# A change to a kernel

A Trainium2 kernel in raw Bass. Each change is traced through the code before it is run; then its result is given, and at the end why.

## The inputs

From the reference program:

~~~python
D_MODEL = 1024
BATCH = 1
SEQ = 512
DEPTH = 1
N_GROUPS = 4
GROUP_WIDTH = D_MODEL // N_GROUPS
HEAD_DIM = 64
GROUP_HEADS = GROUP_WIDTH // HEAD_DIM
CONV_CH = GROUP_WIDTH
CONV_WIDTH = 3
NSA_HEADS = GROUP_HEADS
CMP_LEN = 32
CMP_STRIDE = 16
SLC_LEN = 64
N_SLC = 16
WINDOW = 512
CMP_HIDDEN = GROUP_WIDTH
MLA_HEADS = GROUP_HEADS
Q_LORA = 3 * GROUP_WIDTH // 4
KV_LORA = GROUP_WIDTH // 2
NOPE_DIM = HEAD_DIM
ROPE_DIM = HEAD_DIM // 2
V_DIM = HEAD_DIM
ROPE_THETA = 10000.0
SB_HEADS = GROUP_HEADS
N_BUCKETS = 32
MAX_DISTANCE = 128
D_FF = 4 * D_MODEL
Q_BLOCK = 128
EPS = 1e-6
A_SIZES = [CONV_CH] * 3
NSA_SIZES = [NSA_HEADS * HEAD_DIM] + [HEAD_DIM] * 6 + [3 * NSA_HEADS]
MLA_SIZES = [Q_LORA, KV_LORA, ROPE_DIM]
SB_SIZES = [SB_HEADS * HEAD_DIM] * 3
IN_SIZES = A_SIZES + NSA_SIZES + MLA_SIZES + SB_SIZES
IN_COLS = sum(IN_SIZES)
f32 = jnp.float32
MEM_LEN = 256
HG_HEADS = 4
HG_KEY_DIM = 128
HG_VAL_DIM = 128
HG_KW = HG_HEADS * HG_KEY_DIM
HG_CHUNK = 64
def setup_inputs(seed=0):
    out = dict(first_inputs(seed))
    for name, value in second_inputs(seed + 1).items():
        if name != "x":
            out[name + "_2"] = value
    return out
def setup_inputs(seed=0):
    import zlib
    import numpy as np
    out = dict(_drawn_inputs(seed))
    spreads = {}
    factors = {'conv_b': 6.658,
     'nsa_q_norm': 8.0,
     'nsa_k_norm': 8.0,
     'mla_q_a_norm': 7.111,
     'mla_kv_norm': 5.164,
     'mla_q_norm': 7.855,
     'mla_k_norm': 7.165,
     'out_norm_w': 3.592,
     'norm2_w': 3.543,
     'norm_mix_2': 8.0,
     'lower_bounds_2': 8.0,
     'hg_norm_2': 8.0,
     'attn_sink_2': 8.0,
     'norm_mem_2': 8.0,
     'norm_mem_kv_2': 8.0,
     'norm_ffn_2': 20.468,
     'conv_b_2': 56.433,
     'final_norm_2': 8.039}
    for name, (base, spread) in spreads.items():
        noise = np.random.default_rng([zlib.crc32(name.encode()), seed]).standard_normal(out[name].shape)
        drawn = base * np.exp(spread * noise) if base else spread * noise
        out[name] = __import__('jax').numpy.asarray(drawn.astype(out[name].dtype))
    for name, factor in factors.items():
        out[name] = (out[name] * factor).astype(out[name].dtype)
    return out
~~~

## The kernel

This version passes the check below. Parts that the changes do not touch are left out, as marked.

~~~python
import math
from contextlib import ExitStack
import numpy as np
import concourse.bass as bass
from concourse import mybir
ALU = mybir.AluOpType
ACT = mybir.ActivationFunctionType
AX_X = mybir.AxisListType.X
F32 = mybir.dt.float32
F32R = mybir.dt.float32r
I32 = mybir.dt.int32
U32 = mybir.dt.uint32
P = 128
S = 512
D = 1024
TT = S // P
KT = D // P
# ... lines 18 to 22 left out
PAIRS = 2
PART = 1024
N_CMP = 31
STRIP = 640
FWD = 992
# ... lines 28 to 32 left out
def make_consts():
    parts = {}
# ... lines 35 to 38 left out
    row, col = np.arange(P)[:, None], np.arange(P)[None, :]
# ... lines 40 to 75 left out
    at, where = 0, {}
# ... lines 77 to 93 left out
def two_blocks(nc, A, out):
    consts, where, _ = make_consts()
    ctx = ExitStack()
    with ctx:
        def sb(name, cols, dt=F32):
            return ctx.enter_context(nc.sbuf_tensor(name, [P, cols], dt))
        def sem(name):
            return ctx.enter_context(nc.semaphore(name))
        SHARED = where["suffix"][0]
# ... lines 103 to 108 left out
        for names in (b1_names, b2_names):
            at = SHARED
# ... lines 111 to 120 left out
        col_at, at = {}, 0
# ... lines 122 to 124 left out
        def col(name, i=0, rows=slice(0, P)):
            return col_sb[rows, col_at[name] + i:col_at[name] + i + 1]
# ... lines 127 to 138 left out
        sq = sb("sq", 4 * S)
# ... lines 140 to 153 left out
        def ar(i, n=1):
            return arena[:, i * S:(i + n) * S]
        bank = [ctx.enter_context(nc.psum_tensor(f"bank{i}", [P, S], F32)) for i in range(8)]
        ident, ones, blk64 = const("ident"), const("ones"), const("blk64")
# ... lines 158 to 194 left out
        nrm_rb = sem("nrm_rb")
# ... lines 196 to 228 left out
        def link(eng, who, ins):
            own[who][0] += 1
            ins.then_inc(own[who][1], 1)
            eng.wait_ge(own[who][1], own[who][0])
# ... lines 233 to 240 left out
        def wide(name, w, c0, r0=0, cols=256):
# ... lines 242 to 300 left out
        def part_list(i):
# ... lines 302 to 306 left out
            for cols, c0, src, *base in loads[i]:
                k, c = src.shape[1], src.shape[2]
                at = base[0] if base else 0
# ... lines 310 to 487 left out
        def taken(eng, name):
            n = tile_at[name]
            who = tiles[n][1]
            eng.wait_ge(taken_act if who == "act" else taken_dve, count(who, n + 1))
# ... lines 492 to 495 left out
        def filled(eng, name):
            eng.wait_ge(tile_filled, tile_at[name] + 1)
            return bank[bank_at[name]]
# ... lines 499 to 501 left out
        def raw_part(name):
            load_name, c0, cols, _ = w_parts[w_part_at[name]]
            if cols == D:
                return slot(load_name)[:, c0:c0 + D].rearrange("p (k c) -> p k c", c=P)
# ... lines 506 to 510 left out
        def part(buf, name):
# ... lines 512 to 514 left out
            at = (pair_at[name] % PAIRS) * PART
            return buf[:, at:at + KT * cols].rearrange("p (k c) -> p k c", c=cols)
        next_part = {"act": 0, "pool": 0, "dve": w_part_at["wo0"]}
        def round_weights(eng, upto):
            while next_part["act"] <= w_part_at[upto]:
# ... lines 520 to 522 left out
                if name not in LAST_PARTS and pair_at[name] >= PAIRS:
# ... lines 524 to 526 left out
                    else:
                        filled(eng, last)
# ... lines 529 to 531 left out
        def ahead(eng, name):
            i = min(w_part_at[name] + PAIRS, *(w_part_at[e] for e in PHASE_ENDS if w_part_at[e] >= w_part_at[name]))\
                if name not in PHASE_ENDS else w_part_at[name]
            round_weights(eng, part_names[i])
# ... lines 536 to 538 left out
        def split_on_dve(eng, upto):
            while next_part["dve"] <= upto:
# ... lines 541 to 543 left out
                if name == "wo0":
# ... lines 545 to 557 left out
        SZ = 10
        CQ, MQ, MK = 10, 12, 16
        SQT, SKT, CKV = 20, 22, 24
# ... lines 561 to 575 left out
        yt = (ar(AB), ar(AB + 1), ar(AQ), ar(AQ + 1), ar(KS2), ar(KW2), ar(SQT), ar(SQT + 1)).__getitem__
# ... lines 577 to 579 left out
        norms, norm_at = [], {}
        def add_norm(name, src, lhs, rows, width, n, outs):
            norm_at[name] = len(norms)
            norms.append((src, lhs, rows, width, n, outs))
        lo, hi = slice(0, 64), slice(64, P)
        add_norm("cq", [ar(CQ), ar(CQ + 1)[lo]], [ones, ones[lo]], P, S, 192, [
            (ar(CQ), ar(CQ), col("qa"), (0, P)), (ar(CQ + 1)[lo], ar(CQ + 1)[lo], col("qa", 1, lo), (0, 64))])
        add_norm("ckv", [ar(CKV)], [ones], P, S, P, [(ar(CKV), ar(CKV), col("kvn"), (0, P))])
        add_norm("kskw", [ar(KSKW)], [blk64], P, S, 64, [
            (ar(KS2)[lo], ar(KSKW)[lo], col("kn12", 0, lo), (0, 64)),
# ... lines 590 to 611 stand in the diff
            if u >= 2:
                eng.wait_ge(nrm_ss, u - 1)
            for i, a in enumerate(src):
                r0 = a.shape[0]
                last = nc.scalar.activation(sq[0:r0, (2 * (u % 2) + i) * S:(2 * (u % 2) + i) * S + w], a, ACT.Square)
            last.then_inc(nrm_sq, 1)
        def norm_sums(eng, name):
            u = norm_at[name]
# ... lines 620 to 630 stand in the diff
            u = norm_at[name]
            _, _, rows, w, n, _ = norms[u]
            eng.wait_ge(nrm_ss, u + 1)
# ... lines 634 to 640 stand in the diff
            u = norm_at[name]
            _, _, _, w, _, outs = norms[u]
            eng.wait_ge(nrm_rb, u + 1)
            for o, a, gain, (r0, r1) in outs:
                last = nc.vector.scalar_tensor_tensor(o, a, gain, rb[r0:r1, (u % 2) * S:(u % 2) * S + w],
                                                      ALU.mult, ALU.mult)
            last.then_inc(nrm_out, 1)
        def normed(eng, name):
            eng.wait_ge(nrm_out, norm_at[name] + 1)
# ... lines 650 to 666 left out
        def big_square(eng, name, k):
# ... lines 668 to 672 left out
            nc.scalar.activation(sq[:, (n % 2) * S:(n % 2) * S + w], src(k), ACT.Square).then_inc(big_sq, 1)
        def square_sum(eng, k):
            eng.wait_ge(big_sq, k + 1)
            nc.tensor.matmul(bank[BIG_BANK][:, :], ones, tile(sq, k % 2), start=k == 0, stop=k == 7).then_inc(big_add, 1)
        def in_factor(eng):
            eng.wait_ge(big_add, 8)
            link(eng, "act", nc.scalar.activation(in_rb[:, :], bank[BIG_BANK][:, :], ACT.Ln, bias=eps_col, scale=1.0 / D))
            nc.scalar.activation(in_rb[:, :], in_rb[:, :], ACT.Exp, scale=-0.5).then_inc(big_rb, 1)
        def big_sum(eng, name):
            b = big_at[name]
            w = bigs[b][3]
            for k in range(8):
                n = 8 * b + k
                eng.wait_ge(big_sq, n + 1)
                s_k = sq[:, (n % 2) * S:(n % 2) * S + w]
# ... lines 688 to 694 left out
        def big_total(eng, name):
# ... lines 696 to 698 left out
            nc.tensor.matmul(bank[BIG_BANK][:, 0:w], ones, acc[:, 0:w], start=True, stop=True).then_inc(big_ss, 1)
        def big_factor(eng, name):
# ... lines 701 to 703 left out
            link(eng, "act", nc.scalar.activation(rb[:, 0:w], bank[BIG_BANK][:, 0:w], ACT.Ln, bias=eps_col,
                                                  scale=1.0 / D))
            nc.scalar.activation(rb[:, 0:w], rb[:, 0:w], ACT.Exp, scale=-0.5).then_inc(big_rb, 1)
        def big_apply(eng, name):
# ... lines 708 to 710 left out
            for k in range(8):
                nc.vector.scalar_tensor_tensor(dst(k), src(k), col(gain, k), rb[:, 0:w], ALU.mult, ALU.mult)\
                    .then_inc(big_out, 1)
        def mix_whole(eng, k):
            nc.vector.scalar_tensor_tensor(ar(12 + k), xt(k), col("nmix", k), rb[:, 0:S], ALU.mult, ALU.mult)\
# ... lines 716 to 724 left out
        def gained_high(eng, name, k, last_tile=None):
# ... lines 726 to 728 left out
            nc.scalar.activation(nt(k)[0], src(k), ACT.Copy, scale=col(gain, k)).then_inc(big_high, 1)
        def gained_low(eng, name, k):
# ... lines 731 to 733 left out
            nc.vector.scalar_tensor_tensor(low, src(k), col(gain, k), high.bitcast(F32), ALU.mult, ALU.subtract)\
                .then_inc(big_out, 1)
        LAST_TILES = ("wo7", "up31", "va", "mx7", "memo7", "u2_21")
        def nt_free(eng, name, k):
            if k == KT - 1:
                filled(eng, name)
# ... lines 740 to 760 left out
        def part_round(eng, name):
            src, (high, _) = splits[split_src_at[name]]
            nc.scalar.activation(high, src, ACT.Copy).then_inc(part_high, 1)
        def part_rest(eng, name):
            src, (high, low) = splits[split_src_at[name]]
            eng.wait_ge(part_high, split_src_at[name] + 1)
            nc.vector.tensor_tensor(low, src, high.bitcast(F32), ALU.subtract).then_inc(part_out, 1)
        def in_parts(eng, name):
            eng.wait_ge(part_out, split_src_at[name] + 1)
        def round_hidden(eng, name, parts, n, before, up, ready=None, then=None):
# ... lines 771 to 988 left out
        def attend_pe(eng, u0, u1, ahead_by=3, between=None):
# ... lines 990 to 1000 left out
        def attend_act(eng, u0, u1, pair_end, between=None):
# ... lines 1002 to 1014 left out
        def attend_dve_early(eng, u0, u1, between=None):
# ... lines 1016 to 1027 left out
        def attend_dve(eng, u0, u1, between=None):
# ... lines 1029 to 1045 left out
        ST_AT = [0, 512, 896, 1152]
        def stick(h, kt, which):
            at = (SZ * S) + (h % 2) * 2560 + which * 1280 + ST_AT[kt]
            return arena[:, at:at + ST_W[kt]]
        def stick_scores(eng, h, between=None):
# ... lines 1051 to 1080 left out
        def stick_logs(eng, h):
            for kt in range(TT):
# ... lines 1083 to 1091 left out
                nc.scalar.activation(s, s, ACT.Ln, bias=one_col).then_inc(sb_l, 1)
# ... lines 1093 to 1111 left out
        def take_stick(eng, hp):
            eng.wait_ge(sb_o, 2 * hp + 2)
            nc.scalar.activation(yt(6 + hp), bank[OUT_BANK[hp]][:, :], ACT.Copy).then_inc(head_out, 1)
# ... lines 1115 to 1189 left out
        def rec_log(eng, g):
            eng.wait_ge(floor_out, g + 1)
            nc.scalar.activation(G_SUM[g % 2], G_SUM[g % 2], ACT.Ln).then_inc(log_out, 1)
# ... lines 1193 to 1220 left out
        def rec_end_mul(eng, g):
            eng.wait_ge(end_exp, g + 1)
            q, h = G_QUERY[g % 2], g // 2
            at = P - 1 if g % 2 == 0 else 0
# ... lines 1225 to 1292 left out
        def level_scores(eng, g, i):
            at = 8 * g + i
# ... lines 1295 to 1298 left out
            if at >= 2:
                eng.wait_ge(level_out, at - 1)
            for c in range(TT):
                cs = slice(c * P, (c + 1) * P)
                keys, qs = (G_X[(LEVELS * g + i - 1) % N_X],) * 2 if i else (G_KEY[g % 2], ar(QH + g // 2))
                last = nc.tensor.matmul(bank[at % 2][:, cs], keys[:, cs], qs[:, cs], start=True, stop=True)
            last.then_inc(level_mm, 1)
        def level_keep(eng, g, i):
            at = 8 * g + i
            eng.wait_ge(level_mm, at + 1)
            dst = G_SCORE[g % 2].rearrange("p (c t) -> p c t", t=P)
            src = bank[at % 2][:, :].rearrange("p (c t) -> p c t", t=P)
# ... lines 1311 to 1314 left out
            else:
                eng.wait_ge(level_out, at)
# ... lines 1317 to 1319 left out
        def rec_values(eng, h):
# ... lines 1321 to 1324 left out
            for c in range(TT):
# ... lines 1326 to 1329 left out
                    if i >= 0:
                        terms.append((G_STATE[d][:, i * P:(i + 1) * P], G_QUERY[d][:, cs]))
                for n, (a, b) in enumerate(terms):
# ... lines 1333 to 1339 stand in the diff
        mem_sq = sem("mem_sq")
        mem_sum = sem("mem_sum")
        mem_factor = sem("mem_factor")
        mem_normed = sem("mem_normed")
        mem_stored = sem("mem_stored")
        mem_back = sem("mem_back")
        STICK_TURN_AT = (5, 9)
        MEM_KEY_AT = [13 + 8 * i // 5 for i in range(32)]
        def mem_t(k):
            return nt_high[:, 2 * D + 256 * k:2 * D + 256 * (k + 1)]
        def mem_raw_pair(i):
# ... lines 1351 to 1355 left out
        x_tok = ar(16, 8).rearrange("p (t d) -> p t d", d=D)
# ... lines 1357 to 1386 left out
        by_tile("onw", A["out_norm_w"][0])
# ... lines 1388 to 1428 left out
        def _(eng):
# ... lines 1430 to 1458 left out
                    nc.gpsimd.tensor_copy(a, mem_square(0))
                if k < 7:
                    link(eng, "pool", ins)
            ins.then_inc(mem_sum, 1)
# ... lines 1463 to 1470 stand in the diff
            eng.dma_start(const_sb[:, SHARED:SHARED + b2_cols],
                          A["consts"][:, SHARED + b1_cols:SHARED + b1_cols + b2_cols]).then_inc(const2_in, 16)
            eng.dma_start(pos_i.bitcast(I32), A["positions_2"].to_broadcast([P, S])).then_inc(pos_in, 16)
# ... lines 1474 to 1477 left out
            for g in range(8):
                for n in range(LEVELS):
                    level_sub(eng, g, n)
# ... lines 1481 to 1487 stand in the diff
            big_sum(eng, "ffn2")
            big_sum(eng, "fin")
        @block.tensor
        def _(eng):
# ... lines 1492 to 1510 left out
            def features(name, rows=P, big=None, parts=None, ks=range(KT)):
                if 0 in ks:
                    open_tile(eng, name)
                    eng.wait_ge(w_split, w_part_at[name] + 1)
                b = bank[bank_at[name]]
                high, low = part(w_high, name), part(w_low, name)
                for k in ks:
                    if big:
                        big_ready(eng, big, k)
                    if parts:
                        in_parts(eng, f"{parts}{k}")
                    if name == "qr0":
                        eng.wait_ge(mix_low, k + 1)
                    a_high, a_low = nt(k)
                    passes = ((high, a_high), (high, a_low), (low, a_high))
                    for n, (w, a) in enumerate(passes):
                        last = nc.tensor.matmul(b[0:rows, :], w[:, k, 0:rows], a, start=k == 0 and n == 0,
                                                stop=k == KT - 1 and n == 2)
                    if name in LAST_TILES and k < KT - 1:
                        last.then_inc(nt_read, 1)
                if KT - 1 in ks:
                    last.then_inc(tile_filled, 1)
# ... lines 1533 to 1548 left out
            def down(name, hidden_name, parts, n):
                banks = [open_tile(eng, f"{name}{m}") if m < 4 else bank[m] for m in range(KT)]
                def step(k, m):
                    (a_high, a_low), w = nt(k % 8), [part(x, f"{parts}{k}")[:, m, :] for x in (w_high, w_low)]
# ... lines 1553 to 1556 left out
                for k in range(n):
                    in_parts(eng, f"{hidden_name}{k}")
                    eng.wait_ge(w_split, w_part_at[f"{parts}{k}"] + 1)
# ... lines 1560 to 1566 left out
            def bias_tables(h, kind):
# ... lines 1568 to 1570 left out
                y0, w, rows = {"strip": (0, STRIP // 2, P), "fwd": (STRIP, FWD // 2, N_CMP)}[kind]
                for i in range(2):
                    b = open_tile(eng, f"{kind}{h}{i}")
                    nc.tensor.matmul(b[0:rows, 0:w], rel_rep[:, h, 0:rows], hot_sb[:, y0 + i * w:y0 + (i + 1) * w],
# ... lines 1575 to 1577 left out
            def latent_queries(h):
                if h == 0:
                    slot_ready(eng, "small")
                    normed(eng, "cq")
                b = open_tile(eng, f"mq{h}")
# ... lines 1583 to 1585 left out
            def latent_keys(h):
                if h == 0:
                    normed(eng, "ckv")
# ... lines 1589 to 1602 left out
            def turn_query(h):
                taken(eng, f"mq{h}")
# ... lines 1605 to 1607 left out
            def turn_memory():
                slot_ready(eng, "mem")
                mem_tok = slot("mem").rearrange("p (t d) -> p t d", d=D)
# ... lines 1611 to 1616 left out
            def features_and_compress(name, kv, half):
# ... lines 1618 to 1623 left out
                for k in range(KT):
                    features(name, ks=(k,))
# ... lines 1626 to 1633 left out
            features("cq0", big="in1")
# ... lines 1635 to 1637 left out
            features("cq1", 108)
# ... lines 1639 to 1644 left out
            features("ckv")
# ... lines 1646 to 1652 left out
            norm_sums(eng, "cq")
            features("nv")
            bias_tables(1, "fwd")
            norm_sums(eng, "ckv")
            features("kcvc")
            bias_tables(2, "strip")
            turn_tokens(eng, "nvt", "nv", ar(MK))
            features("kskw")
# ... lines 1661 to 1663 left out
            features("n_q0")
# ... lines 1665 to 1667 left out
            norm_sums(eng, "kskw")
            features("n_q1")
# ... lines 1670 to 1673 left out
            norm_sums(eng, "q0")
            features("a_c0")
# ... lines 1676 to 1678 left out
            norm_sums(eng, "q1")
            features("a_c1")
            turn_memory()
            turn_query(1)
            norm_sums(eng, "mk0")
            features("a_u0")
            turn_query(2)
            norm_sums(eng, "mk1")
            features("a_u1")
# ... lines 1688 to 1690 left out
            nc.tensor.matmul(b[:, 0:256], ones, acc[:, 0:256], start=True, stop=True).then_inc(tile_filled, 1)
            norm_sums(eng, "mk2")
            features_and_compress("a_b0", 0, 0)
            norm_sums(eng, "mk3")
            features_and_compress("a_b1", 0, 1)
            norm_sums(eng, "mq0")
            features("s_q0")
            norm_sums(eng, "mq1")
            features_and_compress("s_q1", 1, 0)
            norm_sums(eng, "mq2")
            b = open_tile(eng, "kc")
            eng.wait_ge(hid_out, 1)
            for m in range(2):
                last = nc.tensor.matmul(b[0:64, 0:N_CMP], cw2[:, m, :], hidden[:, m, 0:N_CMP], start=m == 0,
# ... lines 1705 to 1710 stand in the diff
            b = open_tile(eng, "vc")
            eng.wait_ge(hid_out, 2)
            for m in range(2):
                last = nc.tensor.matmul(b[0:N_CMP, 0:64], hidden[:, 2 + m, 0:N_CMP], cw2[:, 2 + m, :], start=m == 0,
# ... lines 1715 to 1720 left out
            normed(eng, "kc")
            def mem_pair(eng, u):
                is_key = u < 32
                name = f"memk{u // 4}" if is_key else f"memv{u // 8 - 4}"
# ... lines 1725 to 1732 left out
                for k in (k0, k0 + 1):
                    if is_key:
                        at = k * 256 + (u // 4 % 2) * P
                        ins = nc.tensor.matmul(b[:, 0:256], sl[:, at:at + P], mem_t(k), start=k == 0, stop=k == KT - 1)
# ... lines 1737 to 1742 left out
            def mem_key_pair(eng, u):
                if u < 8:
                    features(f"s_v{u // 4}", ks=range(2 * (u % 4), 2 * (u % 4) + 2))
# ... lines 1746 to 1753 left out
            for h in range(4):
                if h + 1 < 4:
                    stick_scores(eng, h + 1, lambda eng, kt: mem_pair(eng, 32 + 8 * h + kt))
                stick_sums(eng, h, lambda eng, kt: mem_pair(eng, 36 + 8 * h + kt - (4 if h == 3 else 0)))
# ... lines 1758 to 1768 stand in the diff
                    big_total(eng, "ffn1")
            down("dn", "h", "wd", 32)
            for h in range(4):
                features(f"qa{h}", big="mix" if h == 0 else None)
                if h == 0:
                    big_total(eng, "mix")
            features("ka")
            features("va")
            eng.wait_ge(const2_in, 16)
            for i in range(5):
                features(f"qr{i}" if i < 4 else "z0")
# ... lines 1780 to 1787 left out
            def half_tile(eng, u):
# ... lines 1789 to 1797 left out
                for late in range(2):
                    name = gqa_tile(u, late)
                    if name:
                        features(name, ks=range(4 * late, 4 * late + 4))
# ... lines 1802 to 1804 left out
            def att_branch(m, k):
# ... lines 1806 to 1808 left out
                at = 256 * k + (m % 2) * P
                ins = nc.tensor.matmul(bank[bank_at[f"att{m}"]][:, :], slot(f"ba{m // 2}")[:, at:at + P], ar(QA + k),
# ... lines 1811 to 1813 left out
            for g in range(8):
                for i in range(8):
# ... lines 1816 to 1820 left out
                    features(f"{('ga', 'gr')[i // 4]}{g}", ks=range(2 * (i % 4), 2 * (i % 4) + 2))
# ... lines 1822 to 1826 left out
            for h in range(4):
                norm_sums(eng, f"r{h}")
            taken(eng, "att7")
            eng.wait_ge(rec_gated, 4)
            for m in range(8):
# ... lines 1832 to 1835 left out
                for k in range(4):
                    at = 512 * k + (m % 4) * P
                    last = nc.tensor.matmul(b[:, :], sl[:, at:at + P], ar(QH + k), start=k == 0, stop=k == 3)
                last.then_inc(tile_filled, 1)
            for m in range(8):
                features(f"mx{m}", parts="g" if m == 0 else None)
            for m in range(8):
                features(f"memq{m}", big="mem" if m == 0 else None)
# ... lines 1844 to 1849 left out
            for m in range(8):
                features(f"memo{m}", parts="o" if m == 0 else None)
            for i in range(11):
                for n in ("g2_", "u2_"):
                    for j in range(2):
                        features(f"{n}{2 * i + j}", big="ffn2" if (i, n, j) == (0, "g2_", 0) else None)
# ... lines 1856 to 1867 left out
        def _(eng):
            nc.scalar.preload_act_table_set("natural_log_exp_and_others")
            def take(name, dst, rows=P, w=S, func=ACT.Copy, scale=1.0, bias=0.0):
                b = filled(eng, name)
                nc.scalar.activation(dst, b[0:rows, 0:w], func, scale=scale, bias=bias).then_inc(taken_act, 1)
# ... lines 1873 to 1885 left out
            ahead(eng, "cq0")
            ahead(eng, "cq1")
            taken(eng, "cq1")
            norm_squares(eng, "cq")
            ahead(eng, "ckv")
            taken(eng, "ckv")
            norm_squares(eng, "ckv")
            take("gates", gates, P, 48, ACT.Exp, -1.0)
            norm_factor(eng, "cq")
            ahead(eng, "nv")
            norm_factor(eng, "ckv")
            ahead(eng, "kcvc")
            ahead(eng, "kskw")
            taken(eng, "kskw")
            norm_squares(eng, "kskw")
            for h in (0, 1):
                take(f"mq{h}", ar(MQ + h)[0:96], 96)
            ahead(eng, "n_q0")
            taken(eng, "n_q0")
            norm_squares(eng, "q0")
            for h in (2, 3):
                take(f"mq{h}", ar(MQ + h)[0:96], 96)
            norm_factor(eng, "kskw")
            ahead(eng, "n_q1")
            taken(eng, "n_q1")
            norm_squares(eng, "q1")
            for h in range(4):
                take(f"mk{h}", ar(MK + h)[0:64], 64)
            norm_factor(eng, "q0")
            ahead(eng, "a_c0")
            norm_factor(eng, "q1")
            eng.wait_ge(rope_out, 1)
            norm_squares(eng, "mk0")
            ahead(eng, "a_c1")
            normed(eng, "kskw")
            for i in range(4):
                take(f"m{i}", mem_raw_pair(i))
            norm_squares(eng, "mk1")
            norm_factor(eng, "mk0")
# ... lines 1925 to 1927 left out
            ahead(eng, "a_u0")
            norm_squares(eng, "mk2")
            norm_factor(eng, "mk1")
            ahead(eng, "a_u1")
            take("memss", mem_rb, w=256, func=ACT.Ln, scale=1.0 / D, bias=eps_col)
            taken(eng, "memss")
            nc.scalar.activation(mem_rb, mem_rb, ACT.Exp, scale=-0.5).then_inc(mem_factor, 1)
            norm_squares(eng, "mk3")
            norm_factor(eng, "mk2")
            ahead(eng, "a_b0")
            eng.wait_ge(rope_out, 5)
            norm_squares(eng, "mq0")
            norm_factor(eng, "mk3")
            def hidden_exp(kv):
                b = filled(eng, f"hid{kv}")
                if kv:
                    eng.wait_ge(hid_out, 1)
                nc.scalar.activation(hid_e[:, :, 0:N_CMP], b[:, 0:64].rearrange("p (a n) -> p a n", n=32)[:, :, 0:N_CMP],
                                     ACT.Exp, scale=-1.0).then_inc(hid_exp, 1)
            ahead(eng, "a_b1")
            hidden_exp(0)
            norm_squares(eng, "mq1")
            norm_factor(eng, "mq0")
            ahead(eng, "s_q0")
# ... lines 1952 to 1964 stand in the diff
            def take_mem_k(eng, u):
                if u - 2 in MEM_KEY_AT[3::4]:
                    m = MEM_KEY_AT[3::4].index(u - 2)
                    take(f"memk{m}", mem_k1[:, 256 * m:256 * (m + 1)], w=256)
            attend_act(eng, 0, N_B1, pair_end_b1, take_mem_k)
            take_mem_k(eng, N_B1)
            stick_logs(eng, 0)
            for h in range(4):
# ... lines 1973 to 1995 stand in the diff
                    if keep_ahead:
                        ahead(eng, f"{tile_name}{k}")
                    if k == 6 and parts:
                        round_weights(eng, parts)
# ... lines 2000 to 2004 left out
            def big_norm_behind(name, tile_name, first):
                for k in range(KT - 1):
                    ahead(eng, f"{tile_name}{k}")
# ... lines 2008 to 2011 left out
                ahead(eng, f"{tile_name}7")
# ... lines 2013 to 2015 left out
                filled(eng, first)
                ahead(eng, first)
                big_factor(eng, name)
            big_norm_behind("ffn1", "wo", "up0")
            def square_up(m):
                filled(eng, f"up{m}")
                ahead(eng, f"up{m}")
# ... lines 2023 to 2046 left out
            filled(eng, "dn7")
# ... lines 2048 to 2052 left out
            filled(eng, "qa0")
            ahead(eng, "qa0")
            big_factor(eng, "mix")
            for h in range(1, 4):
                ahead(eng, f"qa{h}")
            ahead(eng, "ka")
            for k in range(KT):
                mix_high_again(eng, k)
            ahead(eng, "va")
            def sigmoid_of(name, dst, done):
                b = filled(eng, name)
                link(eng, "act", nc.scalar.activation(dst, b[:, :], ACT.Exp, scale=-1.0))
                link(eng, "act", nc.scalar.activation(dst, dst, ACT.Ln, bias=one_col))
                nc.scalar.activation(dst, dst, ACT.Exp, scale=-1.0).then_inc(done, 1)
                ahead(eng, name)
# ... lines 2068 to 2070 left out
            def out_of_tile(eng, u):
# ... lines 2072 to 2077 left out
                elif name[0] == "v":
                    if i >= 2:
                        eng.wait_ge(tile_filled, tile_at[f"vt{i - 2}"] + 1)
                    take(name, tile(strips, i % 2))
                    ahead(eng, name)
# ... lines 2083 to 2089 left out
            def gate_tile(name, dst, n):
                take(name, dst, func=ACT.Exp, scale=-1.0)
                taken(eng, name)
                link(eng, "act", nc.scalar.activation(dst, dst, ACT.Ln, bias=one_col))
                nc.scalar.activation(dst, dst, ACT.Exp, scale=-1.0).then_inc(gate_sig, 1)
                ahead(eng, name)
# ... lines 2096 to 2164 left out
        def _(eng):
# ... lines 2166 to 2169 left out
            def take(name, dst, rows=P, w=S):
                b = filled(eng, name)
                nc.vector.tensor_copy(dst, b[0:rows, 0:w]).then_inc(taken_dve, 1)
# ... lines 2173 to 2191 left out
            def take_normed(name, dst, rows=P):
                b = filled(eng, name)
                nc.vector.tensor_tensor(dst, b[0:rows, :], in_rb[0:rows, :], ALU.mult).then_inc(taken_dve, 1)
# ... lines 2195 to 2203 left out
            def take_bias(h, kind):
                if h:
                    eng.wait_ge(bias_out, 32 * h)
                dst, rows, w = {"strip": (stage_strip, P, STRIP // 2), "fwd": (stage_fwd, N_CMP, FWD // 2)}[kind]
                for i in range(2):
                    take(f"{kind}{h}{i}", dst[:, i * w:(i + 1) * w], rows, w)
            def rope(r, src, dsts, rows):
                eng.wait_ge(turned, r + 1)
                t1, t2 = rope_scratch[rows, 0:S], rope_scratch[rows, S:2 * S]
                nc.vector.tensor_tensor(t1, src[rows], const("cos96")[rows], ALU.mult)
                link(eng, "dve", nc.vector.tensor_tensor(t2, bank[7][rows, :], const("sin96")[rows], ALU.mult))
                for d in dsts:
                    last = nc.vector.tensor_tensor(d[rows], t1, t2, ALU.add)
# ... lines 2217 to 2219 left out
            def gated_conv(i):
                b = filled(eng, f"a_u{i}")
                taken(eng, f"a_c{i}")
                v, y = ar(AB + i), tile(sq, 1 + 2 * i)
# ... lines 2224 to 2226 left out
                link(eng, "dve", nc.vector.tensor_scalar(y, v, col("conv_w", 4 + i), col("conv_b", i),
                                                         ALU.mult, ALU.add))
                link(eng, "dve", nc.vector.scalar_tensor_tensor(y[:, 1:S], v[:, 0:S - 1], col("conv_w", 2 + i),
                                                                y[:, 1:S], ALU.mult, ALU.add))
                link(eng, "dve", nc.vector.scalar_tensor_tensor(y[:, 2:S], v[:, 0:S - 2], col("conv_w", i),
                                                                y[:, 2:S], ALU.mult, ALU.add))
                nc.vector.tensor_tensor(y, y, in_rb[:, :], ALU.mult).then_inc(conv_v, 1)
            def conv_gate(i):
                b = filled(eng, f"a_b{i}")
                eng.wait_ge(conv_v, 2)
                nc.vector.tensor_tensor(yt(i), tile(sq, 1 + 2 * i), b[:, :], ALU.mult).then_inc(taken_dve, 1)
# ... lines 2238 to 2246 left out
            def hidden_silu(kv):
                b = filled(eng, f"hid{kv}")
# ... lines 2249 to 2269 left out
            norm_apply(eng, "cq")
            take_normed("nv", ar(MK))
            take_bias(1, "fwd")
            norm_apply(eng, "ckv")
            take_raw_pairs()
            take_bias(2, "strip")
            take("nvt", nv)
# ... lines 2277 to 2283 left out
            norm_apply(eng, "kskw")
# ... lines 2285 to 2288 left out
            norm_apply(eng, "q0")
            take_normed("a_c0", ar(AB))
            for i in range(2):
                take(f"mv{i}", ar(MV + i))
            query_rope(0)
            norm_apply(eng, "q1")
            take_normed("a_c1", ar(AB + 1))
            query_rope(1)
            norm_apply(eng, "mk0")
            query_rope(2)
            norm_apply(eng, "mk1")
# ... lines 2300 to 2302 left out
            norm_apply(eng, "mk2")
            conv_gate(0)
            norm_apply(eng, "mk3")
            conv_gate(1)
            hidden_silu(0)
            norm_apply(eng, "mq0")
            take_query("s_q0", ar(SQT))
            norm_apply(eng, "mq1")
            take_query("s_q1", ar(SQT + 1))
# ... lines 2312 to 2317 stand in the diff
            take("vc", vc[0:N_CMP], N_CMP, 64)
            eng.wait_ge(mem_factor, 1)
            def normalise_memory(eng, u):
                if u in (4, 8):
                    take_normed(f"s_v{u // 4 - 1}", sv_raw[u // 4 - 1])
                if u - 1 in STICK_TURN_AT:
                    i = STICK_TURN_AT.index(u - 1)
                    b = filled(eng, f"svt{i}")
# ... lines 2326 to 2329 left out
                for k in (2 * u - 16, 2 * u - 15):
                    nc.vector.scalar_tensor_tensor(mem_t(k), mem_raw(k), col("nmkv", k), mem_rb, ALU.mult, ALU.mult)\
                        .then_inc(mem_normed, 1)
            attend_dve_early(eng, 0, N_B1, normalise_memory)
            stick_softplus(eng, 0)
            for h in range(4):
# ... lines 2336 to 2352 stand in the diff
            def add_and_split(name, tile_name):
                for k in range(KT - 1):
                    add_to_residual(f"{tile_name}{k}", k)
# ... lines 2356 to 2362 left out
            add_and_split("ffn1", "wo")
# ... lines 2364 to 2398 left out
                link(eng, "dve", dve.tensor_tensor(low.rearrange("p (d h) -> p d h", h=4), mx, e[:, :, 0, :], ALU.mult))
                link(eng, "dve", dve.tensor_scalar(one_low, low, -1.0, 1.0, ALU.mult, ALU.add))
                link(eng, "dve", dve.tensor_scalar(nsink, sink_sb[:, :], -1.0, None, ALU.mult))
# ... lines 2402 to 2407 stand in the diff
                low_ahead(eng, f"up{m}")
                if m == 6:
                    angles()
# ... lines 2411 to 2416 left out
            for k in range(4):
                part_rest(eng, f"h{k}")
            relu_of(31)
            low_ahead(eng, "up31")
            for k in range(4, 32):
                split_on_dve(eng, w_part_at[f"wd{k - 2}"])
                part_rest(eng, f"h{k}")
# ... lines 2424 to 2433 left out
            for i in range(5):
                name, dst = (f"qa{i}", ar(QA + i)) if i < 4 else ("ka", ar(K_RAW))
                b = filled(eng, name)
# ... lines 2437 to 2446 left out
            def silu_of(h, name, dst, exp_done):
                b = filled(eng, f"{name}{h}")
# ... lines 2449 to 2452 left out
            b = filled(eng, "va")
# ... lines 2454 to 2471 left out
            for i in range(4):
                rope_of(i)
                silu_of(i, "qr", QH, qr_exp)
                if i == 0:
                    take("vat", ar(VA))
                split_on_dve(eng, w_part_at["qr2"] + i)
            def rest_of_tile(eng, u):
# ... lines 2479 to 2487 left out
                elif name:
                    h = int(name[1:])
                    b = filled(eng, f"vt{h}")
# ... lines 2491 to 2496 left out
            def att_gate(m):
                b = filled(eng, f"att{m}")
# ... lines 2499 to 2610 left out
~~~

## The check

Each version is built for the chip and then run in the instruction-level simulator with its race detector on. The run must end, and the outputs must be finite and agree with the reference within bounds. A version can fail by a data race, a semaphore race, a deadlock, NaN or inf, wrong values, a read of memory that it has not written, or a refusal by the build. The simulator fills memory that was never written with NaN and refuses most reads of bytes that still belong to an earlier tile.

## Change 1, to the kernel above

~~~diff
--- before.py
+++ after.py
@@ -590,22 +590,29 @@
             (ar(KS2)[hi], ar(KSKW)[lo], col("kn12", 0, lo), (0, 64)),
             (ar(KW2)[lo], ar(KSKW)[hi], col("kn12", 0, hi), (64, P)),
             (ar(KW2)[hi], ar(KSKW)[hi], col("kn12", 0, hi), (64, P))])
+        def add_out_norm(g):
+            add_norm(f"y{g}", [yt(2 * g), yt(2 * g + 1)], [ones, ones], P, S, 256,
+                     [(yt(2 * g + i), yt(2 * g + i), col("onw", 2 * g + i), (0, P)) for i in range(2)])
         for i in range(2):
             add_norm(f"q{i}", [ar(AQ + i)], [blk64], P, S, 64, [(ar(AQ + i), ar(AQ + i), col("qn"), (0, P))])
         r96 = slice(0, 96)
         for t, base, gain in (("mk", MK, "mkn"), ("mq", MQ, "mqn")):
             for h in range(4):
+                if (t, h) == ("mq", 3):
+                    add_out_norm(0)
                 add_norm(f"{t}{h}", [ar(base + h)[r96]], [ones[r96, r96]], 96, S, 96,
                          [(ar(base + h)[r96], ar(base + h)[r96], col(gain, 0, r96), (0, 96))])
         add_norm("kc", [kc_raw[lo, 0:N_CMP]], [ones[lo, 0:64]], 64, N_CMP, 64, [
             (kc[lo, 0:N_CMP], kc_raw[lo, 0:N_CMP], col("kn0", 0, lo), (0, 64)),
             (kc[hi, 0:N_CMP], kc_raw[lo, 0:N_CMP], col("kn0", 0, lo), (0, 64))])
-        for g in range(4):
-            add_norm(f"y{g}", [yt(2 * g), yt(2 * g + 1)], [ones, ones], P, S, 256,
-                     [(yt(2 * g + i), yt(2 * g + i), col("onw", 2 * g + i), (0, P)) for i in range(2)])
+        for g in range(1, 4):
+            add_out_norm(g)
         for h in range(4):
             add_norm(f"r{h}", [ar(h)], [ones], P, S, P, [(ar(h), ar(h), col("hgn", h), (0, P))])
         NORM_BANK = (4, 5)
+        OUT_NORM_BANK = {"y1": 7, "y2": 7, "y3": 5}
+        def norm_bank(name):
+            return bank[OUT_NORM_BANK.get(name, NORM_BANK[norm_at[name] % 2])]
         def norm_squares(eng, name):
             u = norm_at[name]
             src, _, _, w, _, _ = norms[u]
@@ -620,11 +627,11 @@
             src, lhs, rows, w, _, _ = norms[u]
             eng.wait_ge(nrm_sq, u + 1)
             if u >= 2:
-                eng.wait_ge(nrm_rb, u - 1)
+                eng.wait_ge(nrm_rb, u if name == "y2" else u - 1)
             for i, a in enumerate(src):
                 r0 = a.shape[0]
                 at = (2 * (u % 2) + i) * S
-                last = nc.tensor.matmul(bank[NORM_BANK[u % 2]][0:rows, 0:w], lhs[i], sq[0:r0, at:at + w],
+                last = nc.tensor.matmul(norm_bank(name)[0:rows, 0:w], lhs[i], sq[0:r0, at:at + w],
                                         start=i == 0, stop=i == len(src) - 1)
             last.then_inc(nrm_ss, 1)
         def norm_factor(eng, name):
@@ -634,7 +641,7 @@
             if u >= 2:
                 eng.wait_ge(nrm_out, u - 1)
             r = rb[0:rows, (u % 2) * S:(u % 2) * S + w]
-            link(eng, "act", nc.scalar.activation(r, bank[NORM_BANK[u % 2]][0:rows, 0:w], ACT.Ln,
+            link(eng, "act", nc.scalar.activation(r, norm_bank(name)[0:rows, 0:w], ACT.Ln,
                                                   bias=eps_col[0:rows], scale=1.0 / n))
             nc.scalar.activation(r, r, ACT.Exp, scale=-0.5).then_inc(nrm_rb, 1)
         def norm_apply(eng, name):
@@ -1333,7 +1340,8 @@
                     last = nc.tensor.matmul(bank[6][:, cs], a, b, start=n == 0, stop=n == len(terms) - 1)
             last.then_inc(rec_mm, 1)
         nt_high, nt_low = mem_high[:, :], mem_low[:, :]
-        mem_k1, mem_v1 = nt_low[:, 0:2 * D], nt_low[:, 2 * D:4 * D]
+        mem_k1 = nt_low[:, 0:2 * D]
+        mem_v1 = [ar(i) for i in (24, 25, 28, 29)]
         mem_rb = acc[:, 256:512]
         mem_k_dram = nc.dram_tensor("mem_k_dram", [P, 2 * D], F32).ap()
         mem_v_dram = nc.dram_tensor("mem_v_dram", [P, 2 * D], F32).ap()
@@ -1463,8 +1471,10 @@
             split_weights(eng, "s_v1")
             taken(eng, "memk7")
             eng.dma_start(mem_k_dram, mem_k1).then_inc(mem_stored, 16)
-            taken(eng, "memv3")
-            eng.dma_start(mem_v_dram, mem_v1).then_inc(mem_stored, 16)
+            for h in range(4):
+                taken(eng, f"memv{h}")
+                eng.dma_start(mem_v_dram.rearrange("p (t d) -> p t d", d=D)[:, :, 256 * h:256 * h + 256],
+                              mem_v1[h].rearrange("p (t c) -> p t c", c=256)).then_inc(mem_stored, 16)
             big_sum(eng, "ffn1")
             eng.wait_ge(tile_filled, tile_at["wo0"] + 1)
             eng.wait_ge(big_out, 16)
@@ -1481,7 +1491,7 @@
                     if n == 1:
                         rec_end_diff(eng, g)
             in_parts(eng, "g7")
-            eng.wait_ge(mem_stored, 32)
+            eng.wait_ge(mem_stored, 80)
             eng.dma_start(ar(16, 4), mem_k_dram).then_inc(mem_back, 16)
             eng.dma_start(ar(20, 4), mem_v_dram).then_inc(mem_back, 16)
             big_sum(eng, "mem")
@@ -1705,6 +1715,7 @@
                                         stop=m == 1)
             last.then_inc(tile_filled, 1)
             features_and_compress("s_k0", 1, 1)
+            norm_sums(eng, "y0")
             norm_sums(eng, "mq3")
             norm_sums(eng, "kc")
             features("s_k1")
@@ -1758,11 +1769,16 @@
                 if h == 3:
                     for piece in range(60, 64):
                         mem_pair(eng, piece)
+                if h == 2:
+                    eng.wait_ge(nrm_rb, norm_at["y2"] + 1)
                 stick_values(eng, h)
-            for g in range(4):
-                norm_sums(eng, f"y{g}")
-            for m in range(8):
-                features(f"wo{m}", parts="y" if m == 0 else None)
+                if h < 2:
+                    norm_sums(eng, f"y{h + 1}")
+            features("wo0", parts="y", ks=range(6))
+            norm_sums(eng, "y3")
+            features("wo0", parts="y", ks=(6, 7))
+            for m in range(1, 8):
+                features(f"wo{m}")
             for m in range(32):
                 features(f"up{m}", big="ffn1" if m == 0 else None)
                 if m == 0:
@@ -1952,13 +1968,16 @@
             norm_squares(eng, "mq2")
             norm_factor(eng, "mq1")
             ahead(eng, "s_q1")
-            norm_squares(eng, "mq3")
+            taken(eng, "a_b1")
+            norm_squares(eng, "y0")
             norm_factor(eng, "mq2")
             take("kc", kc_raw[0:64, 0:N_CMP], 64, N_CMP)
+            norm_squares(eng, "mq3")
+            ahead(eng, "s_k0")
+            hidden_exp(1)
+            norm_factor(eng, "y0")
             taken(eng, "kc")
             norm_squares(eng, "kc")
-            ahead(eng, "s_k0")
-            hidden_exp(1)
             norm_factor(eng, "mq3")
             norm_factor(eng, "kc")
             ahead(eng, "s_k1")
@@ -1973,23 +1992,28 @@
                 if h + 1 < 4:
                     stick_logs(eng, h + 1)
                 stick_exps(eng, h)
-                if h % 2:
-                    take_stick(eng, h // 2)
+                if h == 0:
+                    norm_squares(eng, "y1")
+                if h == 1:
+                    take_stick(eng, 0)
+                    norm_factor(eng, "y1")
+                    norm_squares(eng, "y2")
+                if h == 2:
+                    norm_factor(eng, "y2")
+                    normed(eng, "y1")
+                    for k in range(4):
+                        part_round(eng, f"y{k}")
             round_weights(eng, "wo1")
+            take_stick(eng, 1)
             eng.wait_ge(head_out, 6)
-            taken(eng, "a_b1")
-            for g in range(4):
-                norm_squares(eng, f"y{g}")
-                if g:
-                    norm_factor(eng, f"y{g - 1}")
-                if g >= 2:
-                    normed(eng, f"y{g - 2}")
-                    filled(eng, "memv3")
-                    for i in range(2):
-                        part_round(eng, f"y{2 * (g - 2) + i}")
+            norm_squares(eng, "y3")
+            normed(eng, "y2")
+            filled(eng, "memv3")
+            for k in (4, 5):
+                part_round(eng, f"y{k}")
             norm_factor(eng, "y3")
-            for k in range(4, 8):
-                normed(eng, f"y{k // 2}")
+            normed(eng, "y3")
+            for k in (6, 7):
                 part_round(eng, f"y{k}")
             def big_norm(name, tile_name, parts=None, keep_ahead=False, then=None):
                 for k in range(KT):
@@ -2312,6 +2336,7 @@
             norm_apply(eng, "mq2")
             take_normed("s_k0", ar(SKT))
             hidden_silu(1)
+            norm_apply(eng, "y0")
             norm_apply(eng, "mq3")
             norm_apply(eng, "kc")
             take_normed("s_k1", ar(SKT + 1))
@@ -2336,17 +2361,20 @@
                 if h + 1 < 4:
                     stick_softplus(eng, h + 1)
                 stick_shift(eng, h)
-                take(f"memv{h}", mem_v1.rearrange("p (t d) -> p t d", d=D)[:, :, 256 * h:256 * h + 256])
+                take(f"memv{h}", mem_v1[h])
+                if h == 1:
+                    norm_apply(eng, "y1")
+                if h == 2:
+                    norm_apply(eng, "y2")
+                    eng.wait_ge(mem_stored, 16)
+                    for k in range(4):
+                        part_rest(eng, f"y{k}")
             split_on_dve(eng, w_part_at["wo1"])
-            for g in range(4):
-                norm_apply(eng, f"y{g}")
-                if g == 1:
-                    eng.wait_ge(mem_stored, 32)
-                if g:
-                    part_rest(eng, f"y{2 * g - 2}")
-                    part_rest(eng, f"y{2 * g - 1}")
-            part_rest(eng, "y6")
-            part_rest(eng, "y7")
+            for k in (4, 5):
+                part_rest(eng, f"y{k}")
+            norm_apply(eng, "y3")
+            for k in (6, 7):
+                part_rest(eng, f"y{k}")
             def add_to_residual(name, k):
                 b = filled(eng, name)
                 nc.vector.tensor_tensor(xt(k), xt(k), b[:, :], ALU.add).then_inc(taken_dve, 1)
@@ -2402,6 +2430,8 @@
             def relu_of(m):
                 b = filled(eng, f"up{m}")
                 eng.wait_ge(big_rb, big_at["ffn1"] + 1)
+                if m == 24:
+                    eng.wait_ge(mem_stored, 80)
                 dve.scalar_tensor_tensor(ar(m), b[:, :], 0.0, rb[:, 0:S], ALU.max, ALU.mult).then_inc(taken_dve, 1)
             for m in range(31):
                 relu_of(m)
~~~

### Trace

1. Hunks in order.
 - Norm list: y0 moves between mq2 and mq3. y1 and y2 sums go to bank 7, y3 to bank 5.
 - `norm_sums`/`norm_factor`: bank through `norm_bank`; y2 waits `nrm_rb >= u`.
 - `mem_v1`: `nt_low[:, 2*D:4*D]` becomes arena tiles 24, 25, 28, 29.
 - Pool queue: one memv store becomes four, all on `mem_stored`; its later wait goes from 32 to 80.
 - PE: y0 sums after s_k0, y1/y2 sums inside the stick loop, y3 sums inside wo0.
 - ACT: squares, factors and `part_round` of y move to match.
 - DVE: applies and `part_rest` move; `mem_stored` is waited at 16; relu 24 waits 80.

2. Norm indices. cq 0, ckv 1, kskw 2, q0 3, q1 4, mk0-3 5 to 8, mq0-2 9 to 11, y0 12, mq3 13, kc 14, y1 15, y2 16, y3 17, r0 18. All printed queues must follow this order. ACT squares: mq2, y0, mq3, kc. PE sums: mq2, y0, mq3, kc. ACT factors: mq2, y0, mq3, kc. DVE applies: mq2, y0, mq3, kc. They agree, and r0 keeps its index.

3. Does y0 overwrite live scratch? u = 12 uses `sq` tiles 0 and 1. Tile 1 holds the convolution product of i = 0, read by `conv_gate(0)`. ACT now does `taken(eng, "a_b1")` first, and `conv_gate(1)` follows `conv_gate(0)` on DVE. That wait also covers yt(0) and yt(1). Closed.

4. Can the y0/mq3/kc stretch lock? ACT: squares y0, factor mq2, take kc, squares mq3 (needs `nrm_ss >= 12`, mq2's sum), hidden_exp(1), factor y0 (needs `nrm_ss >= 13`). PE issues kc, then s_k0 with its compress, then y0's sum. hidden_exp(1) needs only the compress, already ahead of y0's sum. Squares kc need `nrm_ss >= 13`, which y0's sum gives. DVE runs hidden_silu(1) before applying y0, and hidden_exp(1) comes before factor y0. No cycle.

5. Stick loop, h = 0. ACT squares y1 (`nrm_ss >= 14`) into `sq` tiles 2 and 3; PE sums it after stick_values(0) into bank 7. The squares no longer follow `wait_ge(head_out, 6)`. Are yt(2), yt(3) complete? Their writer is in lines left out. ACT has passed stick_logs(1) and stick_exps(0) by then, whose waits are also left out, so no fault can be shown.

6. h = 1. ACT: stick_logs(2), stick_exps(1), take_stick(0) (`sb_o >= 2`), factor y1 (`nrm_ss >= 16`), squares y2. PE: stick_values(1), then y2's sum waits `nrm_sq >= 17` and `nrm_rb >= 16`. The latter says y1's factor has read bank 7 before y2 overwrites it. DVE applies y1 on `nrm_rb >= 16`, after memv1, whose pairs PE issues before stick_values(1). No cycle.

7. h = 2. PE issues stick_scores(3) and stick_sums(2), then waits `nrm_rb >= 17` before stick_values(2). ACT gives that in factor y2, after stick_logs(3) and stick_exps(2), neither depending on stick_values(2). The wait also guards bank 7 if stick_values(2) writes it; OUT_BANK is not printed. DVE applies y2 after softplus(3), shift(2) and memv2. No cycle.

8. ACT then rounds y0 to y3. If the y splits use `nt`, the high tiles 0 to 3 are `nt_high` columns 0 to 2047, while `mem_t(k)` occupies 2048 to 4095. Tiles 4 to 7 are rounded after `filled(eng, "memv3")`. No overlap.

9. The low halves of y0 to y3 fall in `nt_low` columns 0 to 2047, which is `mem_k1 = nt_low[:, 0:2 * D]`. `eng.dma_start(mem_k_dram, mem_k1).then_inc(mem_stored, 16)` reads it. DVE guards the overwrite with `eng.wait_ge(mem_stored, 16)`. Does 16 mean that this store has finished?

10. The Pool queue issues the memk store, then for each h `taken(eng, f"memv{h}")` and a store with `.then_inc(mem_stored, 16)`. No wait on `mem_stored` stands between them. DVE has taken memv0, memv1 and memv2 before its wait, so up to four stores may be in flight there: memk, memv0, memv1, memv2. Together they can add 64, and any 16 of those satisfy the wait. Increments of memk and memv0 mixed can bring 16 while memk is unfinished.

11. Could one queue order them? The Trainium skill's page DMA: Bandwidth & Descriptors says the 16 engines finish independently, that two DMAs in flight on one semaphore can let a wait pass before the earlier has fully landed, and asks for a semaphore per in-flight slot. Sharing the Pool queue orders nothing across the 16 engines. Engine 0 may have posted for memk and memv0 while engine 15 has posted for neither. The old code waited 32 with exactly two stores, the full total, so no partial mixture could meet it. The new 16 is a partial total. The suspicion stands.

12. The other waits: stores total 16 + 4 × 16 = 80. `wait_ge(mem_stored, 80)` on Pool and at relu 24 is the full sum, so both are sound. The relu wait at m = 24 precedes writes to ar(24), 25, 28 and 29 in order.

13. The memv store: source [P, 2, 256] from a 512-column tile, destination DRAM columns 256h to 256h+255 of each of two 1024-column halves. Shapes match, each element is named once, and the four stores together cover all 2048 columns. Earlier owners of ar(25), 28 and 29 are mostly in lines left out.

14. Tail. ACT: take_stick(1), `head_out >= 6`, squares y3, round y4 and y5 after `normed` y2. DVE: rest y4 and y5, apply y3, rest y6 and y7. PE: wo0 for k = 0 to 5 needs y0 to y5, then y3's sum in bank 5, then k = 6, 7. y3's factor needs only that sum. No cycle. wo0's bank is not printed, so sharing with bank 5 cannot be judged.

15. Weighing: the norm order, the counts of 80 and the PE/ACT/DVE handshakes close. The wait in step 9 does not: increments of memk, memv0, memv1 and memv2 can all meet 16, on every schedule where the later stores are issued without completion of the first. The data overlap behind it (DVE writing `mem_k1` under a DMA read) is a consequence of that ambiguity. The forecast is a semaphore race at `wait_ge(mem_stored, 16)`; the residual doubt is whether the detector takes one queue's stores as completing in order.

Verdict before the run: it fails with a semaphore race (chance of passing: 24 in 100).

### Result

The version failed with a semaphore race.

~~~text
SemaphoreRace: DVE (I-12806) waits for semaphore $209 mem_stored >= 16, which can be met by Pool (I-456) (incremented it to 16) and also by Pool (I-462) (incremented it to 64): on hardware the wait may pass after either.
~~~

## Why change 1 failed

Another version passed the same check. Against the failing version:

~~~diff
--- before.py
+++ after.py
@@ -1349,7 +1349,8 @@
         mem_sum = sem("mem_sum")
         mem_factor = sem("mem_factor")
         mem_normed = sem("mem_normed")
-        mem_stored = sem("mem_stored")
+        mem_k_stored = sem("mem_k_stored")
+        mem_v_stored = sem("mem_v_stored")
         mem_back = sem("mem_back")
         STICK_TURN_AT = (5, 9)
         MEM_KEY_AT = [13 + 8 * i // 5 for i in range(32)]
@@ -1470,11 +1471,11 @@
             ins.then_inc(mem_sum, 1)
             split_weights(eng, "s_v1")
             taken(eng, "memk7")
-            eng.dma_start(mem_k_dram, mem_k1).then_inc(mem_stored, 16)
+            eng.dma_start(mem_k_dram, mem_k1).then_inc(mem_k_stored, 16)
             for h in range(4):
                 taken(eng, f"memv{h}")
                 eng.dma_start(mem_v_dram.rearrange("p (t d) -> p t d", d=D)[:, :, 256 * h:256 * h + 256],
-                              mem_v1[h].rearrange("p (t c) -> p t c", c=256)).then_inc(mem_stored, 16)
+                              mem_v1[h].rearrange("p (t c) -> p t c", c=256)).then_inc(mem_v_stored, 16)
             big_sum(eng, "ffn1")
             eng.wait_ge(tile_filled, tile_at["wo0"] + 1)
             eng.wait_ge(big_out, 16)
@@ -1491,7 +1492,8 @@
                     if n == 1:
                         rec_end_diff(eng, g)
             in_parts(eng, "g7")
-            eng.wait_ge(mem_stored, 80)
+            eng.wait_ge(mem_k_stored, 16)
+            eng.wait_ge(mem_v_stored, 64)
             eng.dma_start(ar(16, 4), mem_k_dram).then_inc(mem_back, 16)
             eng.dma_start(ar(20, 4), mem_v_dram).then_inc(mem_back, 16)
             big_sum(eng, "mem")
@@ -2366,7 +2368,7 @@
                     norm_apply(eng, "y1")
                 if h == 2:
                     norm_apply(eng, "y2")
-                    eng.wait_ge(mem_stored, 16)
+                    eng.wait_ge(mem_k_stored, 16)
                     for k in range(4):
                         part_rest(eng, f"y{k}")
             split_on_dve(eng, w_part_at["wo1"])
@@ -2431,7 +2433,7 @@
                 b = filled(eng, f"up{m}")
                 eng.wait_ge(big_rb, big_at["ffn1"] + 1)
                 if m == 24:
-                    eng.wait_ge(mem_stored, 80)
+                    eng.wait_ge(mem_v_stored, 64)
                 dve.scalar_tensor_tensor(ar(m), b[:, :], 0.0, rb[:, 0:S], ALU.max, ALU.mult).then_inc(taken_dve, 1)
             for m in range(31):
                 relu_of(m)
~~~

The change puts five Pool-queue stores on one semaphore: `eng.dma_start(mem_k_dram, mem_k1).then_inc(mem_stored, 16)` and then one store per `memv{h}`, with no wait on `mem_stored` between them. DVE, at h == 2, waits `eng.wait_ge(mem_stored, 16)`, which is meant to say that `mem_k1` has been read. 16 is a partial total of 80. DVE has by then taken memv0 to memv2, so memk and three value stores may be in flight. The message names two increments that can meet the wait: Pool I-456 (to 16) and Pool I-462 (to 64). By the count, 64 is the fourth of the five, so I-462 is likely the memv2 store and I-456 the memk store.

The deciding rule is from the Trainium skill's DMA page: engines finish independently, and two DMAs in flight on one semaphore can let a wait pass before the earlier has landed; it asks for one semaphore per in-flight slot. The message applies it.

The repair gives memk its own `mem_k_stored`, waited at its full 16, and the four values `mem_v_stored`, waited at 64. That cures it. A chip is exposed too: the wait can pass while memk is unfinished, and `part_rest` then likely overwrites `mem_k1` (its destinations are in left-out lines). Harm on a chip: not run.

The trace in hindsight. Steps 9 to 11 decided it, and the message confirms them: the wait for 16 can be met by a later store's increment, up to 64, as step 10 counted. Two steps say "needs only" where the printed code has one more wait: in step 4 `hidden_exp(1)` also waits `hid_out >= 1`, and in step 14 y3's factor also waits on `nrm_out`; ACT has passed waits that cover both by then. Step 6 rested partly on unprinted lines for the order of memory pairs, step 5 on the writers of yt(2) and yt(3), step 8 on `nt` holding the y splits, and steps 7 and 14 on banks not printed. The result settles step 15's doubt: the checker does not take the increments of one queue's stores on one semaphore as landing in order. The pass of the repaired version, which keeps the norm moves and the arena tiles, shows that those open places do not fail this check. The totals of 80 in step 12 were sound; the repair splits Pool's into 16 and 64, and relu 24 then waits 64 on `mem_v_stored`.

To carry over. When a change adds DMAs to a semaphore that another engine waits on, check that every increment a wait does not count is ordered after the wait or after the increments it counts; without such an order, give the DMA its own semaphore or wait for the total of those in flight.
